# A change to a kernel

A Trainium2 kernel in Tile for eight cores. Each change is traced through the code before it is run; then its result is given, and at the end why.

## The inputs

From the reference program:

~~~python
D_MODEL = 1024
BATCH = 1
SEQ = 1024
DEPTH = 1
MIX_WIDTH = D_MODEL
GDN_WIDTH = MIX_WIDTH // 2
GDN_HEAD_DIM = 64
GDN_HEADS = GDN_WIDTH // GDN_HEAD_DIM
GDN_CHUNK = 64
CONV_K = 5
SGU_WIDTH = MIX_WIDTH - GDN_WIDTH
SGU_GROUPS = 4
SGU_GROUP_DIM = SGU_WIDTH // SGU_GROUPS
SGU_CHUNK = 128
FF_DIM = 4 * D_MODEL
EPS = 1e-6
SPLIT_SIZES = (GDN_WIDTH, GDN_WIDTH, GDN_WIDTH, GDN_WIDTH,
               GDN_HEADS, GDN_HEADS, GDN_HEADS, GDN_HEADS,
               SGU_WIDTH, SGU_WIDTH)
SPLIT_POINTS = tuple(int(s) for s in np.cumsum(SPLIT_SIZES)[:-1])
IN_COLS = sum(SPLIT_SIZES)
kernel_name = "hybrid_gdn_sgu_encoder_block"
_first_inputs = setup_float32
_narrow_inputs = setup_float32
~~~

The reference program's inputs, by name, type and shape, before any split over the cores:

~~~text
x: bfloat16 [1, 1024, 1024]
norm_mix: bfloat16 [1, 1024]
w_in: bfloat16 [1, 1024, 3104]
conv_w: bfloat16 [1, 5, 1536]
a_log_fwd: bfloat16 [1, 8]
dt_bias_fwd: bfloat16 [1, 8]
a_log_bwd: bfloat16 [1, 8]
dt_bias_bwd: bfloat16 [1, 8]
gdn_norm: bfloat16 [1, 64]
sgu_v_norm: bfloat16 [1, 4, 128]
sgu_w: bfloat16 [1, 4, 128, 128]
sgu_b: bfloat16 [1, 4, 128]
sgu_out_norm: bfloat16 [1, 4, 128]
w_out: bfloat16 [1, 1024, 1024]
norm_ffn: bfloat16 [1, 1024]
w_ff1: bfloat16 [1, 1024, 4096]
w_ff2: bfloat16 [1, 4096, 1024]
norm_final: bfloat16 [1024]
~~~

## The kernel

This version passes the check below.

~~~python
from contextlib import ExitStack
import numpy as np
import ml_dtypes
from concourse import bass, mybir
AF = mybir.ActivationFunctionType
ALU = mybir.AluOpType
AX = mybir.AxisListType
BF = mybir.dt.bfloat16
F32 = mybir.dt.float32
EPS = 1e-6
LEVELS = (1, 2, 4, 8, 16, 32)
def input_shard_spec():
    head = (None, ("core_a", "core_b", "hbm"))
    return {
        "a_log_fwd": head,
        "a_log_bwd": head,
        "dt_bias_fwd": head,
        "dt_bias_bwd": head,
    }
def _consts():
    i = np.arange(128)
    same = (i[:, None] // 64) == (i[None, :] // 64)
    gt = i[:, None] > i[None, :]
    lt = i[:, None] < i[None, :]
    eq = i[:, None] == i[None, :]
    pm = (i % 64)[:, None]
    c = np.arange(64)[None, :]
    parts = {
        "ls0": same & gt,
        "ls1": same & lt,
        "ui0": same & (lt | eq),
        "ui1": same & (gt | eq),
        "ones_bd": same,
        "uc0": pm <= c,
        "uc1": pm >= c,
        "mb0": np.where(c >= pm, 0.0, -1000.0),
        "mb1": np.where(c <= pm, 0.0, -1000.0),
        "i64": pm == c,
    }
    for b in LEVELS:
        for d in range(2):
            cc = np.array([x for x in range(64) if (x // b) % 2 == d])[None, :]
            parts["nm%d_%d" % (b, d)] = -1.0 * ((pm // (2 * b) == cc // (2 * b)) & ((pm // b) % 2 == 1 - d))
    off, cols, at = {}, [], 0
    for k, v in parts.items():
        v = np.asarray(v, dtype=np.float32)
        off[k] = (at, v.shape[1])
        cols.append(v)
        at += v.shape[1]
    early = [eq, i[:, None] == (i[None, :] + 64) % 128, (i[:, None] // 64) == np.arange(2)[None, :]]
    early = np.concatenate([np.asarray(v, dtype=np.float32) for v in early], axis=1)
    return np.concatenate(cols, axis=1).astype(ml_dtypes.bfloat16), off, early.astype(ml_dtypes.bfloat16)
def kernel(tc, ins, outs):
    nc = tc.nc
    carr, coff, iarr = _consts()
    cdram = nc.inline_tensor(carr, name="kconsts")
    idram = nc.inline_tensor(iarr, name="kident")
    x = ins["x"][0]
    w_in = ins["w_in"][0].rearrange("(k p) c -> p k c", p=128)
    ET = mybir.EngineType
    with ExitStack() as es:
        pool = es.enter_context(tc.sbuf_pool(name="sb", bufs=1))
        pp = es.enter_context(tc.psum_pool(name="ps", bufs=8))
        rpool = es.enter_context(tc.sbuf_pool(name="rot", bufs=2))
        wpool = es.enter_context(tc.sbuf_pool(name="wpool", bufs=11))
        es.enter_context(tc.manual_schedule(engines={ET.PE, ET.Activation, ET.DVE, ET.SP}))
        OFF = {"osq": "th0", "sj": "th3", "svr": "th1", "svg": "dr1", "WQ": "cdiag", "QQ": "xdiag", "PT": "wgs", "mixT": "th2", "vnr": "dr0", "gn": "xs0", "gated": "junk", "junk2": "junk", "hT": "act", "ffT": "u1", "wg": "u1", "xp": "u2", "x2": "u2", "x2b": "tok", "x3": "uw2", "uw": "uw2"}
        def S(name, shape, dt=BF):
            return pool.tile(shape, dt, name=name, tag=OFF.get(name, name))
        def R(name, shape, dt=BF):
            return rpool.tile(shape, dt, name=name, tag={"rl": "xsq", "ot": "xsum"}.get(name, name))
        def PS(shape, dt=F32, name="ps"):
            return pp.tile(shape, dt, name=name, tag="ps")
        def W(name, shape):
            return wpool.tile(shape, BF, name=name, tag="w")
        V, A, G, T = nc.vector, nc.scalar, nc.gpsimd, nc.tensor
        mm = T.matmul
        wg = S("wg", [128, 8, 256])
        wgate_all = S("wgate_all", [128, 8, 32])
        xT_ = [W("xT%d" % h, [128, 4, 1024]) for h in range(2)]
        def xT(k):
            return xT_[k // 4][:, k % 4, :]
        cst = S("cst", [128, carr.shape[1]])
        ident_t = S("ident", [128, 258])
        ident, swap, oneblk = ident_t[:, 0:128], ident_t[:, 128:256], ident_t[:, 256:258]
        nmr = S("nmr", [8, 128])
        rows = S("rows", [16, 128])
        cwr = S("cwr", [5, 3, 64])
        par = S("par", [128, 4])
        gdn_bc = S("gdn_bc", [128, 64])
        vg_bc = S("vg_bc", [128, 512])
        nfin_bc = S("nfin_bc", [128, 1024])
        xo = S("xo", [128, 1024])
        sgw = S("sgw", [128, 4, 128])
        w_sv = W("w_sv", [128, 8, 512])
        w_su = W("w_su", [128, 8, 512])
        w_out = [W("wout%d" % h, [128, 4, 1024]) for h in range(2)]
        w1 = [W("w1_%d" % f, [128, 8, 512]) for f in range(8)]
        def C(key):
            a, n = coff[key]
            return cst[:, a:a + n]
        i64 = C("i64")
        for k in range(8):
            nc.sync.dma_start_transpose(out=xT(k), in_=x[:, k * 128:(k + 1) * 128])
            if k == 4:
                pid_s = nc.sync.partition_id()
                nc.sync.dma_start(out=xo[:], in_=x[bass.ds(pid_s * 128, 128), :])
        pid_a = nc.scalar.partition_id()
        pid_g = nc.gpsimd.partition_id()
        w_head = w_in[:, :, 0:2048].rearrange("p k (j c) -> p k j c", j=4)[:, :, :, bass.ds(pid_a * 64, 64)]
        for k in range(8):
            nc.scalar.dma_start(out=wg[:, k, :].rearrange("p (j c) -> p j c", j=4), in_=w_head[:, k])
            if k == 0:
                nc.scalar.dma_start(out=nmr[:], in_=ins["norm_mix"][0].rearrange("(k p) -> k p", p=128))
                nc.scalar.dma_start(out=ident_t[:], in_=idram[:, :])
        A.preload_act_table_set("natural_log_exp_and_others")
        zz = S("zz", [128, 512])
        V.memset(zz[:], 0.0)
        cw = ins["conv_w"][0]
        G.dma_start(out=cwr[:], in_=cw.rearrange("t (j c) -> t j c", j=3)[:, :, bass.ds(pid_g * 64, 64)])
        G.dma_start(out=wgate_all[:], in_=w_in[:, :, 2048:2080])
        for j, nm in enumerate(("a_log_fwd", "a_log_bwd", "dt_bias_fwd", "dt_bias_bwd")):
            G.dma_start(out=par[:, j:j + 1], in_=ins[nm][0:1, 0:1].to_broadcast([128, 1]))
        nc.sync.dma_start(out=cst[:], in_=cdram[:, :])
        nc.sync.dma_start(out=w_sv[:], in_=w_in[:, :, 2592:3104])
        nc.sync.dma_start(out=w_su[:], in_=w_in[:, :, 2080:2592])
        nc.sync.dma_start(out=rows[0:8, :], in_=ins["norm_ffn"][0].rearrange("(k p) -> k p", p=128))
        nc.sync.dma_start(out=rows[8:12, :], in_=ins["sgu_out_norm"][0])
        nc.sync.dma_start(out=rows[12:16, :], in_=ins["sgu_b"][0])
        nc.sync.dma_start(out=sgw[:], in_=ins["sgu_w"][0].rearrange("g t s -> t g s"))
        nc.sync.dma_start(out=gdn_bc[:], in_=ins["gdn_norm"][0:1, :].to_broadcast([128, 64]))
        nc.sync.dma_start(out=vg_bc[:], in_=ins["sgu_v_norm"][0:1].rearrange("a g c -> a (g c)").to_broadcast([128, 512]))
        for h in range(2):
            nc.sync.dma_start(out=w_out[h][:], in_=ins["w_out"][0].rearrange("(k p) c -> p k c", p=128)[:, 4 * h:4 * h + 4, :])
        for f in range(8):
            nc.sync.dma_start(out=w1[f][:], in_=ins["w_ff1"][0].rearrange("(k p) c -> p k c", p=128)[:, :, f * 512:(f + 1) * 512])
            if f == 3:
                nc.sync.dma_start(out=nfin_bc[:], in_=ins["norm_final"][:].unsqueeze(0).to_broadcast([128, 1024]))
        def bc8(ap, n=64):
            return ap.unsqueeze(1).to_broadcast([128, 8, n])
        def sc64(ap):
            return ap.unsqueeze(2).to_broadcast([128, 8, 64])
        epsb = S("epsb", [128, 1], F32)
        ones1 = S("ones1", [128, 1])
        onesm = S("onesm", [128, 128])
        V.memset(epsb[:], EPS)
        V.memset(ones1[:], 1.0)
        V.memset(onesm[:], 1.0)
        def warm(ps, n):
            for _ in range(n):
                mm(ps[:], lhsT=zz[:, 0:128], rhs=zz[:], start=True, stop=True)
        wps = PS([128, 512], name="warm")
        warm(wps, 6)
        nps = PS([128, 8], name="nps")
        nT = S("nT", [128, 8], F32)
        mm(nps[:], lhsT=nmr[:], rhs=ident[0:8, 0:8], start=True, stop=True)
        V.tensor_copy(nT[:], nps[:])
        warm(wps, 5)
        wgs = S("wgs", [128, 8, 256])
        wgate = S("wgate", [128, 8, 4])
        wgate2 = S("wgate2", [128, 8, 4])
        sgn = S("sgn", [128, 4])
        G.tensor_copy(wgate[:], wgate_all[:].rearrange("p k (g h) -> p k g h", h=8)[:, :, :, bass.ds(pid_g, 1)].rearrange("p k g h -> p k (g h)"))
        V.memset(sgn[:, 0:2], -1.0)
        V.memset(sgn[:, 2:4], 1.0)
        Q_, K_, V_, Z_ = range(4)
        ss_b = PS([128, 8], name="ss")
        gt_b = PS([128, 8, 4], name="gt")
        pj = [PS([128, 512], name="pj%d" % j) for j in range(4)]
        rT = S("rT", [128, 16], F32)
        cwT = S("cwT", [128, 3, 5], F32)
        cdiag = S("cdiag", [128, 3, 5, 128])
        xdiag = S("xdiag", [128, 3, 5, 128])
        xoT = S("xoT", [128, 8, 128])
        swT = S("swT", [128, 4, 128])
        xss = S("xss", [128, 1], F32)
        xr = S("xr", [128, 1], F32)
        ea = S("ea", [128, 2], F32)
        junk = S("junk", [128, 1024])
        mm(ss_b[:], lhsT=zz[:, 0:128], rhs=zz[:, 0:8], start=True, stop=False)
        mm(gt_b[:].rearrange("p a b -> p (a b)"), lhsT=zz[:, 0:128], rhs=zz[:, 0:32], start=True, stop=False)
        def gates(k):
            for t in range(8):
                mm(gt_b[:, t, :], lhsT=xT(k)[:, t * 128:(t + 1) * 128], rhs=wgate2[:, k, :], start=False, stop=False, skip_group_check=True)
        for k in range(8):
            V.tensor_scalar(wgs[:, k, :], wg[:, k, :], nT[:, k:k + 1], None, op0=ALU.mult)
            xsq = R("xsq", [128, 1024])
            V.tensor_mul(xsq[:], xT(k), xT(k))
            if k % 4:
                xs = R("xsum", [128, 1024])
                V.tensor_add(xs[:], xsum[:], xsq[:])
                xsum = xs
            else:
                xsum = xsq
            for j in (K_, V_, Q_, Z_):
                for h in range(2):
                    mm(pj[j][h * 64:h * 64 + 64, :], lhsT=wgs[:, k, j * 64:(j + 1) * 64], rhs=xT(k)[:, h * 512:(h + 1) * 512], start=(k == 0), stop=(k == 7))
            if k % 4 == 3:
                for t in range(8):
                    mm(ss_b[:, t:t + 1], lhsT=xsum[:, t * 128:(t + 1) * 128], rhs=ones1[:], start=False, stop=False, skip_group_check=True)
            if k == 7:
                mm(ss_b[:], lhsT=zz[:, 0:128], rhs=zz[:, 0:8], start=False, stop=True)
            if k == 6:
                tpx = PS([128, 8, 128], BF, name="tpx")
                for kk in range(8):
                    T.transpose(tpx[:, kk, :], xo[:, kk * 128:(kk + 1) * 128], ident)
            if k == 2:
                cps = PS([128, 3, 5], name="cps")
                for j in range(3):
                    for r in (0, 64):
                        mm(cps[r:r + 64, j, :], lhsT=cwr[:, j, :], rhs=ident[0:5, 0:5], start=True, stop=True)
                V.tensor_scalar(cwT[:], cps[:], 0.5, None, op0=ALU.mult)
                V.tensor_mul(wgate2[:], wgate[:], sgn[:].unsqueeze(1).to_broadcast([128, 8, 4]))
                V.tensor_mul(wgate2[:], wgate2[:], nT[:].unsqueeze(2).to_broadcast([128, 8, 4]))
            if k >= 3:
                gates(k - 3)
        for j in (K_, V_, Q_):
            for t in range(5):
                A.mul(cdiag[:, j, t, :], ident, cwT[:, j, t:t + 1])
            for t, lo in ((4, 0), (3, 0), (0, 64), (1, 64)):
                A.mul(xdiag[:, j, t, lo:lo + 64], swap[:, lo:lo + 64], cwT[:, j, t:t + 1])
        V.tensor_mul(xoT[:], tpx[:], nT[:].unsqueeze(2).to_broadcast([128, 8, 128]))
        gates(5)
        gates(6)
        gates(7)
        mm(gt_b[:].rearrange("p a b -> p (a b)"), lhsT=zz[:, 0:128], rhs=zz[:, 0:32], start=False, stop=True)
        lnx = S("lnx", [128, 8], F32)
        rstd = S("rstd", [128, 8], F32)
        rstb = S("rstb", [128, 8])
        A.activation(ea[:], par[:, 0:2], AF.Exp)
        A.activation(lnx[:], ss_b[:], AF.Ln, bias=epsb[:], scale=1.0 / 1024)
        A.activation(rstb[:], lnx[:], AF.Exp, scale=-0.5)
        A.activation(rstd[:], lnx[:], AF.Exp, scale=-0.5)
        rb = S("rb", [128, 512])
        rbp = PS([128, 512], name="rbp")
        for t in range(4):
            for h in range(2):
                mm(rbp[h * 64:h * 64 + 64, t * 128:(t + 1) * 128], lhsT=rstb[:, h * 4 + t:h * 4 + t + 1].to_broadcast([128, 64]), rhs=ident, start=True, stop=True)
        A.copy(rb[:], rbp[:])
        svp = PS([128, 512], name="svp")
        for k in range(8):
            mm(svp[:], lhsT=xoT[:, k, :], rhs=w_sv[:, k, :], start=(k == 0), stop=(k == 7))
        gy = S("gy", [128, 8, 4], F32)
        ga = S("ga", [128, 8, 4], F32)
        V.tensor_mul(gy[:], gt_b[:], rstd[:].unsqueeze(2).to_broadcast([128, 8, 4]))
        V.tensor_add(gy[:, :, 2:4], gy[:, :, 2:4], par[:, 2:4].unsqueeze(1).to_broadcast([128, 8, 2]))
        A.activation(ga[:], gy[:], AF.Abs)
        A.activation(ga[:], ga[:], AF.Exp, scale=-1.0)
        A.activation(ga[:], ga[:], AF.Ln, bias=1.0)
        A.preload_act_table_set("exp_and_others")
        xp = S("xp", [128, 4, 516])
        G.memset(xp[:, :, 0:2], 0.0)
        G.memset(xp[:, :, 514:516], 0.0)
        def xpm(j):
            V.tensor_mul(xp[:, j, 2:514], pj[j][:], rb[:])
        xpm(K_)
        sp = S("sp", [128, 8, 4], F32)
        V.scalar_tensor_tensor(sp[:], gy[:], 0.0, ga[:], op0=ALU.max, op1=ALU.add)
        gf = S("gf", [128, 4, 8], F32)
        ghi = S("ghi", [128, 4, 8])
        glo = S("glo", [128, 4, 8])
        for d in range(2):
            V.tensor_scalar(gf[:, d, :], sp[:, :, 2 + d], ea[:, d:d + 1], -1.0, op0=ALU.mult, op1=ALU.mult)
        V.tensor_scalar(gf[:, 2:4, :], sp[:, :, 0:2].rearrange("p t d -> p d t"), -1.0, None, op0=ALU.mult)
        V.tensor_copy(ghi[:], gf[:])
        V.tensor_sub(glo[:], gf[:], ghi[:])
        dr = [S("dr%d" % d, [128, 8, 64]) for d in range(2)]
        xpm(V_)
        V.tensor_mul(dr[0][:], bc8(C("uc0")), sc64(ghi[:, 0, :]))
        G.tensor_mul(dr[1][:], bc8(C("uc1")), sc64(ghi[:, 1, :]))
        act = S("act", [128, 4, 512])
        th = [S("th%d" % j, [128, 512], F32) for j in range(4)]
        def conv(j):
            cp = PS([128, 512], name="cp%d" % j)
            for t in range(5):
                mm(cp[:], lhsT=cdiag[:, j, t, :], rhs=xp[:, j, t:t + 512], start=(t == 0), stop=(t == 4))
            for (t, n) in ((4, 2), (3, 1)):
                mm(cp[0:64, 512 - n:512], lhsT=xdiag[:, j, t, 0:64], rhs=xp[:, j, 2:2 + n], start=False, stop=True, skip_group_check=True)
            for (t, n) in ((0, 2), (1, 1)):
                mm(cp[64:128, 0:n], lhsT=xdiag[:, j, t, 64:128], rhs=xp[:, j, 514 - n:514], start=False, stop=True, skip_group_check=True)
            return cp
        def tanh(j, cp):
            A.activation(th[j][:], cp[:], AF.Tanh)
        def silu(j, cp):
            V.scalar_tensor_tensor(act[:, j, :], th[j][:], 1.0, cp[:], op0=ALU.add, op1=ALU.mult)
        ssn = {}
        def sumsq(j):
            ssn[j] = PS([128, 4, 2], name="ssn")
            for t in range(4):
                mm(ssn[j][:, t, :], lhsT=sq[:, j, t * 128:(t + 1) * 128], rhs=oneblk, start=True, stop=True)
        def ss8(j):
            return ssn[j][:].rearrange("p t h -> p h t")
        def v8(ap):
            return ap.rearrange("p (h t) -> p h t", h=2)
        def gram(src):
            dst = [PS([128, 4, 64], name="gram") for _ in range(2)]
            for t in range(4):
                for (h, r) in ((0, 0), (1, 64), (0, 64), (1, 0)):
                    c0 = t * 128 + r
                    mm(dst[h][r:r + 64, t, :], lhsT=act[h * 64:h * 64 + 64, K_, c0:c0 + 64], rhs=act[h * 64:h * 64 + 64, src, c0:c0 + 64], start=True, stop=True)
            return dst
        cpk = conv(K_)
        tanh(K_, cpk)
        silu(K_, cpk)
        sq = S("sq", [128, 2, 512])
        V.tensor_mul(sq[:, K_], act[:, K_], act[:, K_])
        ecum = S("ecum", [128, 2, 3, 8], F32)
        gam = S("gam", [128, 2, 8, 64])
        beta = S("beta", [128, 2, 8], F32)
        dps = []
        for d in range(2):
            dp = PS([128, 8, 64], name="dp%d" % d)
            mm(dp[:], lhsT=ident, rhs=bc8(C("mb%d" % d)), start=True, stop=False)
            mm(dp[:], lhsT=ident, rhs=sc64(ghi[:, 2 + d, :]), start=False, stop=False)
            mm(dp[:], lhsT=ident, rhs=sc64(glo[:, 2 + d, :]), start=False, stop=False)
            mm(dp[:], lhsT=C("ls%d" % d), rhs=dr[d][:], start=False, stop=True)
            if d == 0:
                gg = gram(K_)
                sumsq(K_)
            A.activation(gam[:, d], dp[:], AF.Exp)
        cum = PS([128, 2, 3, 8], name="cum")
        for d in range(2):
            for n, key in enumerate(("ui%d" % d, "ls%d" % d, "ones_bd")):
                mm(cum[:, d, n, :], lhsT=C(key), rhs=ghi[:, d, :], start=True, stop=False)
                mm(cum[:, d, n, :], lhsT=C(key), rhs=glo[:, d, :], start=False, stop=True)
        A.activation(ecum[:], cum[:], AF.Exp)
        A.activation(beta[:], gf[:, 2:4, :], AF.Exp)
        svr = S("svr", [128, 512], F32)
        A.copy(svr[:], svp[:])
        rk = S("rk", [128, 8], F32)
        ske = S("ske", [128, 8], F32)
        V.tensor_scalar(v8(ske[:]), ss8(K_), EPS, None, op0=ALU.add)
        V.reciprocal(rk[:], ske[:])
        kn = S("kn", [128, 8], F32)
        lns = S("lns", [128, 2, 8], F32)
        G1 = S("G1", [128, 8, 64])
        for h in range(2):
            V.tensor_mul(G1[:, 4 * h:4 * h + 4], gg[h][:], rk[:, 4 * h:4 * h + 4].unsqueeze(2).to_broadcast([128, 4, 64]))
        MT = S("MT", [128, 2, 8, 64])
        for d in range(2):
            V.tensor_mul(MT[:, d], gam[:, d], G1[:])
        lam = S("lam", [128, 2, 8], F32)
        V.tensor_mul(lam[:], beta[:], rk[:].unsqueeze(1).to_broadcast([128, 2, 8]))
        xpm(Q_)
        xpm(Z_)
        tok = S("tok", [128, 4, 8, 64])
        def totok(a, b):
            tp = PS([128, 2, 4, 128], BF, name="tp")
            for n, j in enumerate((a, b)):
                for t in range(4):
                    T.transpose(tp[:, n, t, :], act[:, j, t * 128:(t + 1) * 128], ident)
            return tp
        def untok(eng, tp, n, j):
            src = tp[:, n].rearrange("p t (h c) -> p t h c", h=2)
            dst = tok[:, j].rearrange("p (h t) c -> p t h c", h=2)
            (eng.tensor_copy if eng is V else eng.copy)(dst, src)
        quads = [(p, r) for p in range(8) for r in (0, 64)]
        Xs = [S("xs%d" % d, [128, 8, 64]) for d in range(2)]
        Ts = [S("ts%d" % d, [128, 8, 64]) for d in range(2)]
        E = {}
        for d in range(2):
            G.tensor_copy(Xs[d][:], bc8(i64))
            G.tensor_copy(Ts[d][:], bc8(i64))
        for b in LEVELS:
            for d in range(2):
                E[b, d] = S("E%d_%d" % (b, d), [128, 8, 64])
                G.memset(E[b, d][:], 0.0)
        kqs = S("kqs", [128, 8, 64])
        q_tok, z_tok, k_tok, v_tok = tok[:, Q_], tok[:, Z_], tok[:, K_], tok[:, V_]
        XP = [PS([128, 8, 64], name="XP%d" % d) for d in range(2)]
        TP = [PS([128, 8, 64], name="TP%d" % d) for d in range(2)]
        for d in range(2):
            mm(XP[d][:], lhsT=ident, rhs=bc8(i64), start=True, stop=True)
            mm(TP[d][:], lhsT=ident, rhs=bc8(i64), start=True, stop=True)
        cps2 = {}
        def do_conv(j):
            cps2[j] = conv(j)
            tanh(j, cps2[j])
        def do_silu(j):
            silu(j, cps2[j])
        def do_z():
            A.activation(th[Z_][:], xp[:, Z_, 2:514], AF.Tanh, scale=0.5)
            G.tensor_mul(th[Z_][:], th[Z_][:], xp[:, Z_, 2:514])
            G.tensor_add(act[:, Z_], th[Z_][:], xp[:, Z_, 2:514])
        def do_lns():
            A.preload_act_table_set("natural_log_exp_and_others")
            A.activation(lns[:, K_, :], ske[:], AF.Ln)
            A.activation(kn[:], lns[:, K_, :], AF.Exp, scale=0.5)
            A.activation(junk[:], xo[:], AF.Square, accum_out=xss[:])
            A.activation(xr[:], xss[:], AF.Ln, scale=1.0 / 1024, bias=epsb[:])
            A.activation(xr[:], xr[:], AF.Exp, scale=-0.5)
        def tok_kv():
            tkv = totok(K_, V_)
            untok(V, tkv, 0, K_)
            untok(A, tkv, 1, V_)
        def gram_q():
            kq = gram(Q_)
            for h in range(2):
                A.copy(kqs[:, 4 * h:4 * h + 4], kq[h][:])
        def tok_qz():
            tqz = totok(Q_, Z_)
            untok(A, tqz, 0, Q_)
            untok(A, tqz, 1, Z_)
        vn = S("vn", [128, 8, 64])
        nec = S("nec", [128, 2, 8], F32)
        dl = S("dl", [128, 2, 8], F32)
        kg = [S("kg%d" % d, [128, 8, 64]) for d in range(2)]
        kd = [S("kd%d" % d, [128, 8, 64]) for d in range(2)]
        dq = [S("dq%d" % d, [128, 8, 64]) for d in range(2)]
        dg = [S("dg%d" % d, [128, 8, 64]) for d in range(2)]
        atT = S("atT", [128, 2, 8, 64])
        zg = S("zg", [128, 8, 64])
        G.tensor_scalar(nec[:], ecum[:, :, 0, :], -1.0, None, op0=ALU.mult)
        G.tensor_mul(dl[:], ecum[:, :, 1, :], lam[:])
        for d in range(2):
            G.tensor_mul(dg[d][:], bc8(i64), sc64(ecum[:, d, 2, :]))
        def operands1():
            for d in range(2):
                G.tensor_mul(kg[d][:], k_tok, sc64(nec[:, d, :]))
            G.tensor_mul(vn[:], v_tok, sc64(kn[:]))
            for d in range(2):
                G.tensor_mul(kd[d][:], k_tok, sc64(dl[:, d, :]))
        def operands2():
            G.tensor_mul(kqs[:], kqs[:], sc64(rk[:]))
            for d in range(2):
                G.tensor_mul(atT[:, d], gam[:, d], kqs[:])
                G.tensor_mul(dq[d][:], bc8(i64), sc64(ecum[:, d, 0, :]))
            G.tensor_mul(sq[:, Q_], act[:, Q_], act[:, Q_])
            G.tensor_mul(zg[:], z_tok, bc8(gdn_bc[:]))
        def half(ap, b, which):
            return ap.rearrange("p (g two b) -> p g two b", two=2, b=b)[:, :, which, :]
        def half8(ap, b, which):
            return ap.rearrange("p t (g two b) -> p (t g) two b", two=2, b=b)[:, :, which, :]
        def sgu_proj(dst, w, ks):
            for k in ks:
                mm(dst[:], lhsT=xoT[:, k, :], rhs=w[:, k, :], start=(k == 0), stop=(k == 7))
        def level(b):
            last = b == LEVELS[-1]
            mx = []
            for d in range(2):
                ps = PS([128, 8, 32], name="mx%d" % d)
                for (p, r) in quads:
                    mm(ps[r:r + 64, p, :], lhsT=MT[r:r + 64, d, p, :], rhs=half(Xs[d][r:r + 64, p, :], b, d), start=True, stop=True)
                mx.append(ps)
            for d in range(2):
                V.tensor_mul(E[b, d][:].rearrange("p t (g two b) -> p t g two b", two=2, b=b)[:, :, :, d, :],
                             mx[d][:].rearrange("p t (g b) -> p t g b", b=b),
                             C("nm%d_%d" % (b, d)).rearrange("p (g b) -> p g b", b=b).unsqueeze(1).to_broadcast([128, 8, 32 // b, b]))
            yield
            for d in range(2):
                if not last:
                    for (p, r) in quads:
                        mm(half(XP[d][r:r + 64, p, :], b, d), lhsT=Ts[d][r:r + 64, p, :], rhs=half(E[b, d][r:r + 64, p, :], b, d), start=False, stop=True, skip_group_check=True)
                for (p, r) in quads:
                    mm(half(TP[d][r:r + 64, p, :], b, 1 - d), lhsT=E[b, d][r:r + 64, p, :], rhs=half(Ts[d][r:r + 64, p, :], b, 1 - d), start=False, stop=True, skip_group_check=True)
                if not last:
                    A.copy(half8(Xs[d][:], b, d), half8(XP[d][:], b, d))
                if d == 0:
                    A.copy(half8(Ts[d][:], b, 1 - d), half8(TP[d][:], b, 1 - d))
                else:
                    V.tensor_copy(half8(Ts[d][:], b, 1 - d), half8(TP[d][:], b, 1 - d))
            yield
        fill = {
            1: ([lambda: do_conv(V_)], []),
            2: ([lambda: do_silu(V_), lambda: do_conv(Q_)], [do_z]),
            4: ([lambda: do_silu(Q_), tok_kv], [do_lns, operands1]),
            8: ([gram_q], [tok_qz]),
            16: ([], []),
            32: ([], []),
        }
        for b in LEVELS:
            g = level(b)
            for part in range(2):
                next(g)
                for fn in fill[b][part]:
                    fn()
        operands2()
        uw = S("uw", [128, 2, 8, 128])
        for d in range(2):
            for hh in range(2):
                ps = PS([128, 4, 128])
                for p4 in range(4):
                    p = hh * 4 + p4
                    for (o, rhs) in ((0, vn), (64, kg[d])):
                        for r in (0, 64):
                            mm(ps[r:r + 64, p4, o:o + 64], lhsT=Ts[d][r:r + 64, p, :], rhs=rhs[r:r + 64, p, :], start=True, stop=True)
                if hh == 0:
                    V.tensor_copy(uw[:, d, 0:4, :], ps[:])
                else:
                    A.copy(uw[:, d, 4:8, :], ps[:])
        sup = PS([128, 512], name="sup")
        sgu_proj(sup, w_su, range(4))
        def U(d, p, r):
            return uw[r:r + 64, d, p, 0:64]
        def NW(d, p, r):
            return uw[r:r + 64, d, p, 64:128]
        PT = S("PT", [128, 2, 8, 64])
        PN = S("PN", [128, 8, 64])
        QQ = S("QQ", [128, 2, 8, 64])
        WQ = S("WQ", [128, 2, 8, 64])
        p1 = [PS([128, 8, 64]) for _ in range(2)]
        pn = PS([128, 8, 64])
        for p in range(8):
            for d in range(2):
                for hh in range(2):
                    o, r = d * 64, ((hh + d) % 2) * 64
                    h = r // 64
                    mm(p1[h][o:o + 64, p, :], lhsT=i64[r:r + 64, :], rhs=dg[d][r:r + 64, p, :], start=True, stop=False)
                    mm(p1[h][o:o + 64, p, :], lhsT=NW(d, p, r), rhs=kd[d][r:r + 64, p, :], start=False, stop=True)
            for d in range(2):
                o = r = d * 64
                mm(pn[o:o + 64, p, :], lhsT=i64[r:r + 64, :], rhs=dg[d][r:r + 64, p, :], start=True, stop=False)
                mm(pn[o:o + 64, p, :], lhsT=kd[d][r:r + 64, p, :], rhs=NW(d, p, r), start=False, stop=True)
        A.copy(PN[:], pn[:])
        V.tensor_copy(PT[:, 0], p1[0][:])
        A.copy(PT[:, 1], p1[1][:])
        p2 = [PS([128, 8, 64]) for _ in range(2)]
        for p in range(8):
            for d in range(2):
                for hh in range(2):
                    o, r = d * 64, ((hh + d) % 2) * 64
                    mm(p2[r // 64][o:o + 64, p, :], lhsT=kd[d][r:r + 64, p, :], rhs=U(d, p, r), start=True, stop=True)
        V.tensor_copy(QQ[:, 0], p2[0][:])
        A.copy(QQ[:, 1], p2[1][:])
        p3 = [PS([128, 8, 64], name="p3") for _ in range(2)]
        for p in range(8):
            for d in range(2):
                for hh in range(2):
                    o, r = d * 64, ((hh + d) % 2) * 64
                    h = r // 64
                    mm(p3[h][o:o + 64, p, :], lhsT=q_tok[r:r + 64, p, :], rhs=dq[d][r:r + 64, p, :], start=True, stop=False)
                    mm(p3[h][o:o + 64, p, :], lhsT=NW(d, p, r), rhs=atT[r:r + 64, d, p, :], start=False, stop=True)
        P2 = S("P2", [128, 8, 64])
        Q2 = S("Q2", [128, 8, 64])
        b1, b2 = PS([128, 8, 64], name="b1"), PS([128, 8, 64], name="b2")
        for p in range(8):
            for d in range(2):
                o, e = d * 64, 1 - d
                mm(b1[o:o + 64, p, :], lhsT=PN[o:o + 64, p, :], rhs=PT[o:o + 64, e, p, :], start=True, stop=True)
        for p in range(8):
            for d in range(2):
                o, e = d * 64, 1 - d
                mm(b2[o:o + 64, p, :], lhsT=PT[o:o + 64, e, p, :], rhs=QQ[o:o + 64, d, p, :], start=True, stop=False)
                mm(b2[o:o + 64, p, :], lhsT=i64[o:o + 64, :], rhs=QQ[o:o + 64, e, p, :], start=False, stop=True)
        A.copy(P2[:], b1[:])
        V.tensor_copy(Q2[:], b2[:])
        A.copy(WQ[:, 0], p3[0][:])
        A.copy(WQ[:, 1], p3[1][:])
        ST = S("ST", [128, 8, 64])
        G.memset(ST[0:64, 0, :], 0.0)
        G.memset(ST[64:128, 7, :], 0.0)
        su = S("su", [128, 4, 128])
        sv = S("sv", [128, 4, 128])
        vss = S("vss", [128, 2, 4], F32)
        vr = S("vr", [128, 2, 4], F32)
        s2 = S("s2", [128, 8], F32)
        ln64 = S("ln64", [128, 2], F32)
        G.memset(ln64[:, 0:1], -float(np.log(64.0)))
        G.memset(ln64[:, 1:2], -0.5 * float(np.log(64.0)) - float(np.log(2.0)))
        def scan(s):
            pf, pb = s, 7 - s
            ps = PS([128, 64], name="scan")
            mm(ps[0:64, :], lhsT=P2[0:64, pf, :], rhs=ST[0:64, pf, :], start=True, stop=True)
            mm(ps[64:128, :], lhsT=P2[64:128, pb, :], rhs=ST[64:128, pb, :], start=True, stop=True)
            V.tensor_add(ST[0:64, pf + 1, :], ps[0:64, :], Q2[0:64, pf, :])
            V.tensor_add(ST[64:128, pb - 1, :], ps[64:128, :], Q2[64:128, pb, :])
        A.preload_act_table_set("gelu_and_others")
        scan(0)
        sgu_proj(sup, w_su, range(4, 6))
        A.activation(sv[:].rearrange("p a b -> p (a b)"), svr[:], AF.Gelu, scale=xr[:])
        svg = S("svg", [128, 4, 128])
        G.tensor_mul(svg[:].rearrange("p a b -> p (a b)"), sv[:].rearrange("p a b -> p (a b)"), vg_bc[:])
        scan(1)
        sgu_proj(sup, w_su, range(6, 8))
        A.activation(su[:].rearrange("p a b -> p (a b)"), sup[:], AF.Gelu, scale=xr[:])
        scan(2)
        op = PS([128, 8, 64], name="op")
        mm(op[:].rearrange("p a b -> p (a b)"), lhsT=zz[:, 0:128], rhs=zz[:], start=True, stop=True)
        for d in range(2):
            o, e = d * 64, 1 - d
            for p in range(8):
                mm(op[e * 64:e * 64 + 64, p, :], lhsT=WQ[o:o + 64, e, p, :], rhs=QQ[o:o + 64, d, p, :], start=False, stop=True, skip_group_check=True)
        scan(3)
        w2p = PS([128, 8, 64], name="w2p")
        for p in range(8):
            for d in range(2):
                o, e = d * 64, 1 - d
                mm(w2p[o:o + 64, p, :], lhsT=PN[o:o + 64, p, :], rhs=WQ[o:o + 64, e, p, :], start=True, stop=True)
        A.copy(WQ[0:64, 1], w2p[0:64])
        A.copy(WQ[64:128, 0], w2p[64:128])
        scan(4)
        def o_intra(ps_):
            for p in ps_:
                for d in range(2):
                    for r in (0, 64):
                        mm(op[r:r + 64, p, :], lhsT=atT[r:r + 64, d, p, :], rhs=U(d, p, r), start=False, stop=True, skip_group_check=True)
        o_intra(range(4))
        A.preload_act_table_set("natural_log_exp_and_others")
        scan(5)
        o_intra(range(4, 8))
        sumsq(Q_)
        A.activation(v8(lns[:, Q_, :]), ss8(Q_), AF.Ln, bias=epsb[:])
        A.activation(s2[:], lns[:, Q_, :], AF.Exp, scale=-1.0, bias=ln64[:, 0:1])
        rps = PS([128, 16], name="rps")
        mm(rps[:], lhsT=rows[:], rhs=ident[0:16, 0:16], start=True, stop=True)
        A.copy(rT[:], rps[:])
        tps = PS([128, 4, 128], BF, name="tps")
        for g in range(4):
            T.transpose(tps[:, g, :], sgw[:, g, :], ident)
        A.copy(swT[:], tps[:])
        scan(6)
        for p in range(8):
            for h in range(2):
                mm(op[h * 64:h * 64 + 64, p, :], lhsT=WQ[:, h, p, :], rhs=ST[:, p, :], start=False, stop=True, skip_group_check=True)
        osq = S("osq", [128, 8, 64], F32)
        osb = S("osb", [128, 8, 64])
        sso = S("sso", [128, 8], F32)
        for h in range(2):
            A.activation(osq[:, 4 * h:4 * h + 4, :], op[:, 4 * h:4 * h + 4, :], AF.Square)
            V.tensor_reduce(sso[:, 4 * h:4 * h + 4], osq[:, 4 * h:4 * h + 4, :], axis=AX.X, op=ALU.add)
        ms = S("ms", [128, 8], F32)
        fl = S("fl", [128, 8], F32)
        y1 = S("y1", [128, 8, 64])
        y = S("y", [128, 8, 64])
        sj = S("sj", [128, 4, 128], F32)
        def group_sq(src, n):
            for g in range(4):
                A.activation(sj[:, g, :], src[:, g, :], AF.Square, accum_out=vss[:, n, g:g + 1])
        V.tensor_mul(ms[:], s2[:], sso[:])
        group_sq(sv, 0)
        A.activation(ms[:], ms[:], AF.Ln, scale=1.0 / 64, bias=epsb[:])
        V.tensor_mul(y1[:], op[:], zg[:])
        V.tensor_add(fl[:], ms[:], lns[:, Q_, :])
        A.activation(fl[:], fl[:], AF.Exp, scale=-0.5, bias=ln64[:, 1:2])
        V.tensor_mul(y[:], y1[:], sc64(fl[:]))
        yt = S("yt", [128, 8, 64])
        with tc.collective(replica_groups=[list(range(8))], shared_outs=[yt[:]], sems=1) as cc:
            (recv,) = cc.sems
            inc = cc.remote_dma_broadcast_einops(yt[:], y[:], remote_sem=recv, rearrange="R p S f -> S p R f")
            cc.wait_inc(recv, inc, acquire=[yt[:]])
        A.activation(vr[:, 0, :], vss[:, 0, :], AF.Ln, scale=1.0 / 128, bias=epsb[:])
        A.activation(vr[:, 0, :], vr[:, 0, :], AF.Exp, scale=-0.5)
        vnr = S("vnr", [128, 4, 128])
        for g in range(4):
            V.tensor_scalar(vnr[:, g, :], svg[:, g, :], vr[:, 0, g:g + 1], None, op0=ALU.mult)
        wps = PS([128, 512], name="warm")
        warm(wps, 8)
        mp = PS([128, 4, 128], name="mp")
        for g in range(4):
            mm(mp[:, g, :], lhsT=swT[:, g, :], rhs=vnr[:, g, :], start=True, stop=True)
        gated = S("gated", [128, 4, 128], F32)
        for g in range(4):
            V.scalar_tensor_tensor(gated[:, g, :], mp[:, g, :], rT[:, 12 + g:13 + g], su[:, g, :], op0=ALU.add, op1=ALU.mult)
        group_sq(gated, 1)
        A.activation(vr[:, 1, :], vss[:, 1, :], AF.Ln, scale=1.0 / 128, bias=epsb[:])
        A.activation(vr[:, 1, :], vr[:, 1, :], AF.Exp, scale=-0.5)
        gn = S("gn", [128, 4, 128])
        V.tensor_mul(gn[:], gated[:], vr[:, 1, :].unsqueeze(2).to_broadcast([128, 4, 128]))
        mixT = S("mixT", [128, 8, 128])
        warm(wps, 6)
        w2 = [W("w2_%d" % f, [128, 4, 1024]) for f in range(8)]
        xw = [PS([128, 512], name="xw") for _ in range(2)]
        tpy = PS([128, 4, 128], BF, name="tpy")
        for c in range(4):
            T.transpose(tpy[:, c, :], yt[:, 2 * c:2 * c + 2, :].rearrange("p a b -> p (a b)"), ident)
        V.tensor_copy(mixT[:, 0:4, :], tpy[:])
        tpg = PS([128, 4, 128], BF, name="tpg")
        for g in range(4):
            T.transpose(tpg[:, g, :], gn[:, g, :], ident)
        V.tensor_mul(mixT[:, 4:8, :], tpg[:], rT[:, 8:12].unsqueeze(2).to_broadcast([128, 4, 128]))
        for f in range(8):
            V.tensor_copy(w2[f][0:1, 0, 0:1], yt[0:1, 0, 0:1])
            nc.sync.dma_start(out=w2[f][:], in_=ins["w_ff2"][0].rearrange("(k p) c -> p k c", p=128)[:, 4 * f:4 * f + 4, :])
            if f == 0:
                x2b = S("x2b", [128, 1024])
                for n in range(2):
                    for c in range(4):
                        mm(xw[n][:], lhsT=mixT[:, c, :], rhs=w_out[0][:, c, n * 512:(n + 1) * 512], start=(c == 0), stop=False)
                for n in range(2):
                    for c in range(4, 8):
                        mm(xw[n][:], lhsT=mixT[:, c, :], rhs=w_out[1][:, c - 4, n * 512:(n + 1) * 512], start=False, stop=(c == 7))
                    V.tensor_add(x2b[:, n * 512:(n + 1) * 512], xw[n][:], xo[:, n * 512:(n + 1) * 512])
                hT = S("hT", [128, 8, 128])
                for n in range(2):
                    tp = PS([128, 4, 128], BF)
                    for k in range(4):
                        T.transpose(tp[:, k, :], x2b[:, (4 * n + k) * 128:(4 * n + k + 1) * 128], ident)
                    V.tensor_mul(hT[:, 4 * n:4 * n + 4, :], tp[:], rT[:, 4 * n:4 * n + 4].unsqueeze(2).to_broadcast([128, 4, 128]))
                x2 = S("x2", [128, 1024], F32)
                for n in range(2):
                    V.tensor_add(x2[:, n * 512:(n + 1) * 512], xw[n][:], xo[:, n * 512:(n + 1) * 512])
        x2s = S("x2s", [128, 3], F32)
        junk2 = S("junk2", [128, 1024])
        hr = S("hr", [128, 1], F32)
        for n in range(2):
            A.activation(junk2[:, n * 512:(n + 1) * 512], x2[:, n * 512:(n + 1) * 512], AF.Square, accum_out=x2s[:, n:n + 1])
        V.tensor_add(x2s[:, 2:3], x2s[:, 0:1], x2s[:, 1:2])
        A.activation(hr[:], x2s[:, 2:3], AF.Ln, scale=1.0 / 1024, bias=epsb[:])
        A.activation(hr[:], hr[:], AF.Exp, scale=-1.0)
        ffT = S("ffT", [128, 32, 128])
        for f4 in range(8):
            ps = PS([128, 4, 128])
            for j in range(4):
                for k in range(8):
                    mm(ps[:, j, :], lhsT=w1[f4][:, k, j * 128:(j + 1) * 128], rhs=hT[:, k, :], start=(k == 0), stop=(k == 7))
            rl = R("rl", [128, 4, 128])
            A.activation(rl[:], ps[:], AF.Relu)
            V.tensor_mul(ffT[:, f4 * 4:f4 * 4 + 4, :], rl[:], rl[:])
        ys = [PS([128, 512]) for _ in range(2)]
        for f in range(32):
            for n in range(2):
                mm(ys[n][:], lhsT=ffT[:, f, :], rhs=w2[f // 4][:, f % 4, n * 512:(n + 1) * 512], start=(f == 0), stop=(f == 31))
        x3 = S("x3", [128, 1024], F32)
        for n in range(2):
            V.scalar_tensor_tensor(x3[:, n * 512:(n + 1) * 512], ys[n][:], hr[:, 0:1], x2[:, n * 512:(n + 1) * 512], op0=ALU.mult, op1=ALU.add)
        x3s = S("x3s", [128, 3], F32)
        for n in range(2):
            A.activation(junk2[:, n * 512:(n + 1) * 512], x3[:, n * 512:(n + 1) * 512], AF.Square, accum_out=x3s[:, n:n + 1])
        V.tensor_add(x3s[:, 2:3], x3s[:, 0:1], x3s[:, 1:2])
        fr = S("fr", [128, 1], F32)
        A.activation(fr[:], x3s[:, 2:3], AF.Ln, scale=1.0 / 1024, bias=epsb[:])
        A.activation(fr[:], fr[:], AF.Exp, scale=-0.5)
        ot = R("ot", [128, 1024])
        V.scalar_tensor_tensor(ot[:], x3[:], fr[:, 0:1], nfin_bc[:], op0=ALU.mult, op1=ALU.mult)
        oall = W("oall", [128, 8, 512])
        oal2 = W("oal2", [128, 8, 512])
        for h, ob in enumerate((oall, oal2)):
            with tc.collective(replica_groups=[list(range(8))], shared_outs=[ob[:]], sems=1) as cc:
                (recv,) = cc.sems
                inc = cc.remote_dma_broadcast_einops(ob[:], ot[:, h * 512:(h + 1) * 512], remote_sem=recv, repeat="R p f -> S p R f")
                cc.wait_inc(recv, inc, acquire=[ob[:]])
            nc.sync.dma_start(out=outs[0][0].rearrange("(r p) d -> p r d", p=128)[:, :, h * 512:(h + 1) * 512], in_=ob[:])
~~~

## The check

Each version is built for the chip and then run in the instruction-level simulator with its race detector on. The run must end, and the outputs must be finite and agree with the reference within bounds. A version can fail by a data race, a semaphore race, a deadlock, NaN or inf, wrong values, a read of memory that it has not written, or a refusal by the build. The simulator fills memory that was never written with NaN and refuses most reads of bytes that still belong to an earlier tile. Tile gives a tile its slot at its first write; tiles of one tag take their slots in the order in which the code first writes them, while other ready work may be reordered; a deadlock over slots is found when the kernel is built. The race detector takes semaphore waits and drains, with what follows from them, as order. Queue order serves between TensorE's matmuls and transposes, except in the row-tile case below; on another engine it does not order a compute instruction's write after an earlier compute instruction's read, whatever the distance. It also counts as data races, when nothing orders them, two engines on one PSUM bank and 32-partition quadrant, reads included; two matmuls from different row tiles of one tiling mode into one bank and quadrant; and two Pool instructions in which different Q7 cores both read or both write the same 16 partitions, the cores being counted from each operand's start partition. A wait on an engine's compute instruction covers its earlier compute instructions. Most reads of SBUF or PSUM bytes last written under another tensor's name are refused, padding included.

## Change 1, to the kernel above

~~~diff
--- before.py
+++ after.py
@@ -36,6 +36,8 @@
         "mb0": np.where(c >= pm, 0.0, -1000.0),
         "mb1": np.where(c <= pm, 0.0, -1000.0),
         "i64": pm == c,
+        "fold64": i[:, None] % 64 == i[None, :] % 64,
+        "fold32": i[:, None] % 32 == i[None, :] % 32,
     }
     for b in LEVELS:
         for d in range(2):
@@ -64,11 +66,11 @@
         rpool = es.enter_context(tc.sbuf_pool(name="rot", bufs=2))
         wpool = es.enter_context(tc.sbuf_pool(name="wpool", bufs=11))
         es.enter_context(tc.manual_schedule(engines={ET.PE, ET.Activation, ET.DVE, ET.SP}))
-        OFF = {"osq": "th0", "sj": "th3", "svr": "th1", "svg": "dr1", "WQ": "cdiag", "QQ": "xdiag", "PT": "wgs", "mixT": "th2", "vnr": "dr0", "gn": "xs0", "gated": "junk", "junk2": "junk", "hT": "act", "ffT": "u1", "wg": "u1", "xp": "u2", "x2": "u2", "x2b": "tok", "x3": "uw2", "uw": "uw2"}
+        OFF = {"ot0": "ts0", "ot1": "ts1", "ot2": "xs1", "f64": "E1_0", "f32": "E1_1", "hrb": "E2_0", "y1": "E2_1", "osq": "th0", "sj": "th3", "svr": "th1", "svg": "dr1", "WQ": "cdiag", "QQ": "xdiag", "PT": "wgs", "mixT": "th2", "vnr": "dr0", "gn": "xs0", "gated": "junk", "junk2": "junk", "hT": "act", "ffT": "u1", "wg": "u1", "xp": "u2", "x2": "u2", "x2b": "tok", "x2l": "xoT", "junk3": "sq", "rh": "xsum", "uw": "uw2"}
         def S(name, shape, dt=BF):
             return pool.tile(shape, dt, name=name, tag=OFF.get(name, name))
         def R(name, shape, dt=BF):
-            return rpool.tile(shape, dt, name=name, tag={"rl": "xsq", "ot": "xsum"}.get(name, name))
+            return rpool.tile(shape, dt, name=name, tag={"rl": "xsq", "rh": "xsum"}.get(name, name))
         def PS(shape, dt=F32, name="ps"):
             return pp.tile(shape, dt, name=name, tag="ps")
         def W(name, shape):
@@ -89,7 +91,7 @@
         par = S("par", [128, 4])
         gdn_bc = S("gdn_bc", [128, 64])
         vg_bc = S("vg_bc", [128, 512])
-        nfin_bc = S("nfin_bc", [128, 1024])
+        nfin = [S("nfin64", [128, 512]), S("nfin32", [128, 256])]
         xo = S("xo", [128, 1024])
         sgw = S("sgw", [128, 4, 128])
         w_sv = W("w_sv", [128, 8, 512])
@@ -135,7 +137,10 @@
         for f in range(8):
             nc.sync.dma_start(out=w1[f][:], in_=ins["w_ff1"][0].rearrange("(k p) c -> p k c", p=128)[:, :, f * 512:(f + 1) * 512])
             if f == 3:
-                nc.sync.dma_start(out=nfin_bc[:], in_=ins["norm_final"][:].unsqueeze(0).to_broadcast([128, 1024]))
+                for n in range(2):
+                    nc.sync.dma_start(out=nfin[0][n * 64:n * 64 + 64, :], in_=ins["norm_final"][n * 512:n * 512 + 512].unsqueeze(0).to_broadcast([64, 512]))
+                for n in range(4):
+                    nc.sync.dma_start(out=nfin[1][n * 32:n * 32 + 32, :], in_=ins["norm_final"][n * 256:n * 256 + 256].unsqueeze(0).to_broadcast([32, 256]))
         def bc8(ap, n=64):
             return ap.unsqueeze(1).to_broadcast([128, 8, n])
         def sc64(ap):
@@ -669,7 +674,7 @@
             T.transpose(tpg[:, g, :], gn[:, g, :], ident)
         V.tensor_mul(mixT[:, 4:8, :], tpg[:], rT[:, 8:12].unsqueeze(2).to_broadcast([128, 4, 128]))
         for f in range(8):
-            V.tensor_copy(w2[f][0:1, 0, 0:1], yt[0:1, 0, 0:1])
+            G.tensor_copy(w2[f][0:1, 0, 0:1], yt[0:1, 0, 0:1])
             nc.sync.dma_start(out=w2[f][:], in_=ins["w_ff2"][0].rearrange("(k p) c -> p k c", p=128)[:, 4 * f:4 * f + 4, :])
             if f == 0:
                 x2b = S("x2b", [128, 1024])
@@ -689,6 +694,8 @@
                 x2 = S("x2", [128, 1024], F32)
                 for n in range(2):
                     V.tensor_add(x2[:, n * 512:(n + 1) * 512], xw[n][:], xo[:, n * 512:(n + 1) * 512])
+                x2l = S("x2l", [128, 1024])
+                V.tensor_sub(x2l[:], x2[:], x2b[:])
         x2s = S("x2s", [128, 3], F32)
         junk2 = S("junk2", [128, 1024])
         hr = S("hr", [128, 1], F32)
@@ -696,37 +703,62 @@
             A.activation(junk2[:, n * 512:(n + 1) * 512], x2[:, n * 512:(n + 1) * 512], AF.Square, accum_out=x2s[:, n:n + 1])
         V.tensor_add(x2s[:, 2:3], x2s[:, 0:1], x2s[:, 1:2])
         A.activation(hr[:], x2s[:, 2:3], AF.Ln, scale=1.0 / 1024, bias=epsb[:])
-        A.activation(hr[:], hr[:], AF.Exp, scale=-1.0)
+        hrb16 = S("hrb16", [128, 2])
+        hrb = S("hrb", [128, 128], F32)
+        A.activation(hr[:], hr[:], AF.Exp, scale=-0.5)
         ffT = S("ffT", [128, 32, 128])
+        rls = []
+        def relu_sq(f4):
+            rh = R("rh", [128, 4, 128])
+            V.tensor_mul(rh[:], rls[f4][:], hrb[:].unsqueeze(1).to_broadcast([128, 4, 128]))
+            V.tensor_mul(ffT[:, f4 * 4:f4 * 4 + 4, :], rh[:], rh[:])
         for f4 in range(8):
-            ps = PS([128, 4, 128])
+            ps = PS([128, 4, 128], name="ff1")
             for j in range(4):
                 for k in range(8):
                     mm(ps[:, j, :], lhsT=w1[f4][:, k, j * 128:(j + 1) * 128], rhs=hT[:, k, :], start=(k == 0), stop=(k == 7))
             rl = R("rl", [128, 4, 128])
+            rls.append(rl)
             A.activation(rl[:], ps[:], AF.Relu)
-            V.tensor_mul(ffT[:, f4 * 4:f4 * 4 + 4, :], rl[:], rl[:])
-        ys = [PS([128, 512]) for _ in range(2)]
-        for f in range(32):
-            for n in range(2):
-                mm(ys[n][:], lhsT=ffT[:, f, :], rhs=w2[f // 4][:, f % 4, n * 512:(n + 1) * 512], start=(f == 0), stop=(f == 31))
-        x3 = S("x3", [128, 1024], F32)
-        for n in range(2):
-            V.scalar_tensor_tensor(x3[:, n * 512:(n + 1) * 512], ys[n][:], hr[:, 0:1], x2[:, n * 512:(n + 1) * 512], op0=ALU.mult, op1=ALU.add)
-        x3s = S("x3s", [128, 3], F32)
-        for n in range(2):
-            A.activation(junk2[:, n * 512:(n + 1) * 512], x3[:, n * 512:(n + 1) * 512], AF.Square, accum_out=x3s[:, n:n + 1])
-        V.tensor_add(x3s[:, 2:3], x3s[:, 0:1], x3s[:, 1:2])
-        fr = S("fr", [128, 1], F32)
-        A.activation(fr[:], x3s[:, 2:3], AF.Ln, scale=1.0 / 1024, bias=epsb[:])
-        A.activation(fr[:], fr[:], AF.Exp, scale=-0.5)
-        ot = R("ot", [128, 1024])
-        V.scalar_tensor_tensor(ot[:], x3[:], fr[:, 0:1], nfin_bc[:], op0=ALU.mult, op1=ALU.mult)
-        oall = W("oall", [128, 8, 512])
-        oal2 = W("oal2", [128, 8, 512])
-        for h, ob in enumerate((oall, oal2)):
-            with tc.collective(replica_groups=[list(range(8))], shared_outs=[ob[:]], sems=1) as cc:
-                (recv,) = cc.sems
-                inc = cc.remote_dma_broadcast_einops(ob[:], ot[:, h * 512:(h + 1) * 512], remote_sem=recv, repeat="R p f -> S p R f")
-                cc.wait_inc(recv, inc, acquire=[ob[:]])
-            nc.sync.dma_start(out=outs[0][0].rearrange("(r p) d -> p r d", p=128)[:, :, h * 512:(h + 1) * 512], in_=ob[:])
+            if f4 == 1:
+                V.tensor_copy(hrb16[:, 0:1], hr[:])
+                V.tensor_sub(hrb16[:, 1:2], hr[:], hrb16[:, 0:1])
+                hps = PS([128, 128], name="hps")
+                for n in range(2):
+                    mm(hps[:], lhsT=hrb16[:, n:n + 1].to_broadcast([128, 128]), rhs=ident, start=(n == 0), stop=(n == 1))
+                V.tensor_copy(hrb[:], hps[:])
+                relu_sq(0)
+            if f4 >= 1:
+                relu_sq(f4)
+        groups = ((0, 64), (64, 32), (96, 32))
+        obs = [W("oall", [128, 8, 512])[:]]
+        ob2 = W("oal2", [128, 8, 512])
+        obs += [ob2[:, :, 0:256], ob2[:, :, 256:512]]
+        folds = {64: S("f64", [128, 128], F32), 32: S("f32", [128, 128], F32)}
+        for m in folds:
+            G.tensor_copy(folds[m][:], C("fold%d" % m))
+        junk3 = S("junk3", [128, 512])
+        with tc.collective(replica_groups=[list(range(8))], shared_outs=[obs[0], ob2[:]], sems=3) as cc:
+            for gi, (t0, m) in enumerate(groups):
+                nb = 128 // m
+                cw_ = 1024 // nb
+                ys = PS([128, cw_], name="ys%d" % gi)
+                for si, src in enumerate((x2b, x2l)):
+                    for n in range(nb):
+                        mm(ys[n * m:(n + 1) * m, :], lhsT=ident[:, t0:t0 + m], rhs=src[:, n * cw_:(n + 1) * cw_], start=(si == 0), stop=False)
+                for f in range(32):
+                    for n in range(nb):
+                        mm(ys[n * m:(n + 1) * m, :], lhsT=ffT[:, f, t0:t0 + m], rhs=w2[f // 4][:, f % 4, n * cw_:(n + 1) * cw_], start=False, stop=(f == 31))
+                gs = S("gs%d" % gi, [128, 1], F32)
+                fr = S("fr%d" % gi, [128, 1], F32)
+                ot = S("ot%d" % gi, [128, cw_])
+                A.activation(junk3[:, 0:cw_], ys[:], AF.Square, accum_out=gs[:])
+                fps = PS([128, 1], name="fold")
+                mm(fps[:], lhsT=folds[m][:], rhs=gs[:], start=True, stop=True)
+                A.activation(fr[:], fps[:], AF.Ln, scale=1.0 / 1024, bias=epsb[:])
+                A.activation(fr[:], fr[:], AF.Exp, scale=-0.5)
+                V.scalar_tensor_tensor(ot[:], ys[:], fr[:, 0:1], nfin[0 if m == 64 else 1][:], op0=ALU.mult, op1=ALU.mult)
+                inc = cc.remote_dma_broadcast_einops(obs[gi], ot[:], remote_sem=cc.sems[gi], repeat="R p f -> S p R f")
+                cc.wait_inc(cc.sems[gi], inc, acquire=[obs[gi]])
+                for n in range(nb):
+                    nc.sync.dma_start(out=outs[0][0].rearrange("(r p) d -> p r d", p=128)[t0:t0 + m, :, n * cw_:(n + 1) * cw_], in_=obs[gi][n * m:(n + 1) * m])
~~~

### Trace

1. The hunks, in order.
   - `_consts` gains `fold64` and `fold32`, each [128,128]; `cst` grows by 256 bf16 columns.
   - `OFF` gains `ot0/ot1/ot2`, `f64/f32`, `hrb`, `y1`, `x2l`, `junk3`, `rh`; it loses `x3`. `R` maps `rh` to `xsum`, and `ot` leaves that pool.
   - `nfin_bc` becomes `nfin64` [128,512] and `nfin32` [128,256], filled by six DMAs.
   - The one-element write into `w2[f]` moves from VectorE to Pool.
   - `x2l = x2 - x2b` is added.
   - `hr` becomes an rstd (`scale=-0.5`), is split into `hrb16`, and is spread over the free axis through `hps` into `hrb`; `relu_sq` applies it.
   - The tail becomes three token groups: `ys0..2`, `fold`, `gs`, `fr`, `ot`, and one collective with three semaphores and ten output DMAs.

2. Space and shared tags. `cst` adds 512 B per partition, the `nfin` pair is 1536 B against 2048 B, `y1` gives up its own 1024 B, and the rest are a few bytes each, so there is no growth of note. Fit of the tags: `ot0` 1024 B in `ts0` (8*64*2 = 1024); `ot1` and `ot2` 512 B; `f64`, `f32` and `hrb` 128*4 = 512 B in E tiles of 1024 B; `y1` 1024 B in `E2_1`; `x2l` 2048 B in `xoT` (8*128*2 = 2048); `junk3` 1024 B in `sq`, which has 2048 B. All fit.

3. Does a new tenant wait on a reader that comes after it? `E[1,*]` and `E[2,*]` are last read in levels 1 and 2, long before `y1`, `f64` and `hrb`. `Ts` is last read for `uw`, `Xs[1]` in level 32. `xoT` ends with `sgu_proj(sup, w_su, range(6, 8))`, and `sq` with `sumsq(Q_)`. Each comes earlier on its queue than the new first write, so no slot cycle forms. `x2b` in `tok` has no later tenant and stays readable for the tail.

4. Fresh bytes under the new names. `nfin[0]` is written on partitions 0-63 and 64-127; `nfin[1]` on 0-31, 32-63, 64-95 and 96-127. `hrb16[:, 0:1]` and `[:, 1:2]` are both written before `hps` reads them. `hrb`, the folds, `x2l`, `rh`, `gs`, `fr` and `ot` are written whole before their reads. `junk3` is never read.

5. Pool and `w2[f]`. The `w` tag has 11 slots. First writes run xT0, xT1, w_sv, w_su, wout0, wout1, w1_0..w1_4 (slots 1-11), then w1_5..7 on the three earliest releases. In the same manner w2_0 follows w_su, w2_1 and w2_2 follow the wouts, w2_3 follows w1_0, w2_7 follows w1_4, `oall` follows w1_5 and `oal2` follows w1_6.
   Could Pool stall at w2_3 and block ff1? ff1 of f4 = 0 needs `hT`, w1_0 and PSUM, and none of these comes from a later Pool instruction. By f4 = 4 it needs `hrb`, made by VectorE and TensorE. The folds, also on Pool, are first needed after `ys0`. The w2 loads on SP queue behind these copies, but w1_5..7 were queued earlier. No cycle exists. Pool touches only SBUF here, and `w2[f]` and `yt` both start at partition 0, hence the same Q7 core. The DMA over that element is a write after a write on one tile, which Tile orders with a semaphore.

6. The `hr` path. `hr` = exp(-0.5 ln(mean + eps)). `lhsT=hrb16[:, n:n + 1].to_broadcast([128, 128])` against `ident` gives out[m, c] = hr[c], with hi and lo summed by start at n = 0 and stop at n = 1. `ffT` holds features on partitions and tokens on the free axis, so `hrb` broadcast over j scales each token. The square gives relu² times 1/(mean + eps), what the old tail multiplied in.

7. Rotation of `rl` and `rh`, two slots each. f4 = 0: rl0 is written and nothing consumes it. f4 = 1: rl1 is written; then `hps`, `relu_sq(0)`, `relu_sq(1)`. f4 = 2: rl2 needs rl0 released, and its reader is already earlier on VectorE. f4 = 7 uses rl7 after rl5's reader. Would ScalarE stall before `hr`? `hr` precedes every Relu on the ScalarE queue, so no.

8. PSUM slots. `xw` is released after the `x2` adds, ff1 tiles by their Relu, `hps` by the `hrb` copy. The tail takes ys and fold alternately. Eight slots suffice, and two live tiles never share a bank.

9. The `ys` groups. Group 0: t0 = 0, m = 64, outputs at partitions 0-63 and 64-127, 512 fp32 = 2048 B, one bank. Group 1: t0 = 64, m = 32, starts 0, 32, 64, 96, 256 columns. Group 2: t0 = 96, the same. Does the start of n = 1 erase the sum of n = 0? The Trainium skill's page on PSUM limits the clear to the quadrants the matmul writes; n = 0 covers quadrants 0-1 and n = 1 covers 2-3, and for m = 32 each n has its own. Start is set only at `si == 0`, and stop falls at f = 31. All K are 128, so no two row tiles meet.

10. Values of the tail. `ident[:, t0:t0+m]` selects tokens t0..t0+m-1 of `x2b`, then of `x2l`, whose sum restores x2 to about 16 mantissa bits. `ffT[:, f, t0:t0+m]` times `w2` columns `n * cw_` adds the FF term at partition n*m+j. `gs` holds a token's part sum over `cw_` columns; `fold64` sums partitions equal mod 64, `fold32` mod 32, and returns the total to all copies. The fp32 pair in that matmul agrees in dtype, and its exact ones lose nothing. `nfin[...]` at partition n*m+j holds columns from n*cw_, matching `ot`.

11. Conflicts on `ys`. ScalarE reads it for the Square; VectorE reads it only with `fr`, which depends on `fps`, which depends on `gs` from that Square. These are chained by semaphores, so the two reads of the bank do not overlap. TensorE meanwhile writes another bank. `scalar_tensor_tensor` has one PSUM tensor input.

12. The collective. `shared_outs=[obs[0], ob2[:]]` covers both tiles. Group 1 lands in columns 0-255 of `ob2`, group 2 in 256-511, which are disjoint. Each group has its own `cc.sems[gi]`, so no wait can be met by another group's increments. Could the wait for group 0 block the send of group 1 for ever? Each core sends group 0 before waiting for it, so all eight reach it. Whether the builder takes an `acquire` of half a shared tile is not shown in the printed lines.

13. Output. `obs[gi][n*m:(n+1)*m]` is [m, 8, cw_] and the destination slice [t0:t0+m, :, n*cw_:...] matches. Groups 0, 1 and 2 cover tokens 0-63, 64-95 and 96-127 once each, after the acquire of the same bytes.

14. Weighing: no step leads to a failure. The riskiest new access is the remote write into half of `ob2` beside the output DMA of the other half; it is closed by the disjoint columns and by `cc.wait_inc(cc.sems[gi], inc, acquire=[obs[gi]])`. The remaining doubt is the collective holding compute and three sends. The forecast is that the version passes.

Verdict before the run: it passes the check (chance of passing: 77 in 100).

### Result

The version passed the check.

## Why change 1 passed

A near version deadlocked:

~~~text
concourse.bass_interp.DeadlockException: Deadlock detected!
Tile w2_5_1924 (needed by I-1988, InstTensorCopy from kernel.py::677) is waiting for a slot of tag 'w' of pool 'wpool' (bufs=11); all of that tag's slots are held by w1_2_130, w1_3_131, w1_4_132, w1_5_133, w1_6_134, w1_7_135, w2_0_1919, w2_1_1920, w2_2_1921, w2_3_1922, w2_4_1923.
If the tiles on a line above must be live at the same time, raise bufs= for their tag or give some of them another tag.
Core 0, ins I-1989, InstDMACopy from kernel.py::678 deadlocked waiting for instruction I-1988, InstTensorCopy from kernel.py::677 to complete in instruction I-1989
[cut]
~~~

From that version to this one:

~~~diff
--- before.py
+++ after.py
@@ -675,5 +675,5 @@
         V.tensor_mul(mixT[:, 4:8, :], tpg[:], rT[:, 8:12].unsqueeze(2).to_broadcast([128, 4, 128]))
         for f in range(8):
-            V.tensor_copy(w2[f][0:1, 0, 0:1], yt[0:1, 0, 0:1])
+            G.tensor_copy(w2[f][0:1, 0, 0:1], yt[0:1, 0, 0:1])
             nc.sync.dma_start(out=w2[f][:], in_=ins["w_ff2"][0].rearrange("(k p) c -> p k c", p=128)[:, 4 * f:4 * f + 4, :])
             if f == 0:
~~~

The easiest place to break was the one-element write into `w2[f]`. Tag `w` has 11 slots. w2_0 to w2_2 follow w_su and the two w_out tiles, and w2_3, w2_4 and w2_5 follow w1_0, w1_1 and w1_2. w1_2 is free only after the ff1 matmuls of f4 = 2. The change puts `hps` after f4 = 1, so on TensorE it stands before those matmuls. It reads `hrb16`, which VectorE writes after the loop over f.

In the near version VectorE held that write. It stopped at w2_5, ahead of the `x2s` add and of `hrb16`; `hps` then waits, f4 = 2 never runs, and w1_2 stays held. The message names this point: w2_5 waits, with w1_2 to w1_7 and w2_0 to w2_4 in the slots. The printed part does not name `hps`; that link comes from the code.

`G.tensor_copy(w2[f][0:1, 0, 0:1], yt[0:1, 0, 0:1])` moves the stall to Pool, whose instructions after it make nothing that ff1, `hr` or `hps` needs. The rule: as the check's text and the message say, a tile waits for its slot at its first write; on an engine listed in `manual_schedule`, what is written behind that write waits too.

The earlier kernel kept the VectorE copy safely: its ff1 matmuls had no VectorE input after the loop, and w2_7 needed only f4 = 4, five PSUM tiles.

On a chip. No chip run of this version is shown, and a pass in the simulator leaves that open.

The trace in hindsight. Step 5 decided it: it recounted the `w` slots and asked whether Pool could block ff1. Its order, w2_3 after w1_0 up to w2_7 after w1_4, agrees with the message. It did not spell out that the old VectorE copy would have closed a cycle through `hps`, and its "By f4 = 4" is late: f4 = 2 already stands behind `hps` on TensorE.

Step 12 reasons about the wait as if it ran; by default `cc.wait_inc` executes nothing and itself holds no engine, while later accesses of `obs[gi]` wait. Step 12 left `acquire=` of half a tile open, and step 14 doubted the collective; the pass settles both for this build and simulator. Step 14 ranked the `ob2` write above the Pool move.

To carry over. When a change inserts a TensorE step that needs VectorE between matmuls that free pool slots, check which engine makes the next tiles' first writes and whether it would stall ahead of that VectorE work.
